# A change to a kernel

A Trainium2 kernel in Tile for eight cores. Each change is traced through the code before it is run; then its result is given, and at the end why.

## The inputs

From the reference program:

~~~python
D_MODEL = 1024
BATCH = 1
SEQ = 512
DEPTH = 2
HEAD_DIM = 64
ROPE_DIMS = HEAD_DIM // 4
ROPE_THETA = 500000.0
Q_BLOCK = 128
CONV_W = 3
CONV_WIDTH = 512
DIFF_HEADS = 4
DIFF_V_DIM = 2 * HEAD_DIM
NSA_HEADS = 8
NSA_GROUPS = 2
NSA_HPG = NSA_HEADS // NSA_GROUPS
CMP_BLOCK = 32
CMP_STRIDE = 16
SEL_BLOCK = 64
SEL_TOPK = 16
N_LOCAL_SEL = 2
WINDOW = 512
PHI_HIDDEN = 128
BRANCH_WIDTH = 512
N_BRANCHES = 3
D_FF = 2816
ALPHA = (2 * DEPTH) ** 0.25
BETA = (8 * DEPTH) ** -0.25
LN_EPS = 1e-5
NEG = -1e30
BIG = 1e30
COL_SIZES = (CONV_WIDTH, CONV_WIDTH, CONV_WIDTH,
             DIFF_HEADS * 2 * HEAD_DIM, DIFF_HEADS * 2 * HEAD_DIM, DIFF_HEADS * DIFF_V_DIM,
             NSA_HEADS * HEAD_DIM, 6 * NSA_GROUPS * HEAD_DIM, N_BRANCHES * NSA_HEADS,
             N_BRANCHES * D_MODEL)
D_IN = sum(COL_SIZES)
SPLIT_POINTS = tuple(int(c) for c in np.cumsum(COL_SIZES)[:-1])
kernel_name = 'hybrid_conv_diffattn_nsa_trunk'
_drawn_inputs = setup_float32
def setup_float32(seed: int = 0) -> dict:
    key = jax.random.key(0)
    k = jax.random.split(key, 20)
    def nrm(kk, shape, scale):
        return jax.random.normal(kk, shape, jnp.float32) * scale
    return {
        'x': nrm(k[0], (BATCH, SEQ, D_MODEL), 1.0),
        'w_in': nrm(k[1], (DEPTH, D_MODEL, D_IN), D_MODEL ** -0.5),
        'conv_a_w': nrm(k[2], (DEPTH, CONV_W, CONV_WIDTH), CONV_W ** -0.5),
        'diff_lambda': nrm(k[3], (DEPTH, 4, HEAD_DIM), 0.1),
        'diff_subln': 1.0 + nrm(k[4], (DEPTH, DIFF_V_DIM), 0.02),
        'nsa_cmp_pos': nrm(k[5], (DEPTH, 2, CMP_BLOCK, HEAD_DIM), 0.1),
        'nsa_phi_w1': nrm(k[6], (DEPTH, 2, CMP_BLOCK * HEAD_DIM, PHI_HIDDEN), (CMP_BLOCK * HEAD_DIM) ** -0.5),
        'nsa_phi_w2': nrm(k[7], (DEPTH, 2, PHI_HIDDEN, HEAD_DIM), PHI_HIDDEN ** -0.5),
        'w_branch': nrm(k[8], (DEPTH, N_BRANCHES, BRANCH_WIDTH, D_MODEL), BRANCH_WIDTH ** -0.5),
        'w_o': nrm(k[9], (DEPTH, D_MODEL, D_MODEL), BETA * D_MODEL ** -0.5),
        'ln1_g': 1.0 + nrm(k[10], (DEPTH, D_MODEL), 0.02),
        'ln1_b': nrm(k[11], (DEPTH, D_MODEL), 0.02),
        'ffn_w_up': nrm(k[12], (DEPTH, D_MODEL, 2 * D_FF), D_MODEL ** -0.5),
        'ffn_conv_w': nrm(k[13], (DEPTH, CONV_W, 2 * D_FF), CONV_W ** -0.5),
        'ffn_conv_b': nrm(k[14], (DEPTH, 2 * D_FF), 0.02),
        'ffn_w_down': nrm(k[15], (DEPTH, D_FF, D_MODEL), BETA * D_FF ** -0.5),
        'ln2_g': 1.0 + nrm(k[16], (DEPTH, D_MODEL), 0.02),
        'ln2_b': nrm(k[17], (DEPTH, D_MODEL), 0.02),
    }
def setup_float32(seed=0):
    import zlib
    import numpy as np
    out = dict(_drawn_inputs(seed))
    spreads = {}
    factors = {'diff_lambda': 6.817, 'diff_subln': 8.0, 'nsa_cmp_pos': 8.0, 'ffn_conv_b': 5.922}
    for name, (base, spread) in spreads.items():
        noise = np.random.default_rng([zlib.crc32(name.encode()), seed]).standard_normal(out[name].shape)
        drawn = base * np.exp(spread * noise) if base else spread * noise
        out[name] = __import__('jax').numpy.asarray(drawn.astype(out[name].dtype))
    for name, factor in factors.items():
        out[name] = (out[name] * factor).astype(out[name].dtype)
    return out
def setup_inputs():
    return {k: jnp.asarray(v).astype(jnp.bfloat16) for k, v in setup_float32(0).items()}
~~~

## The kernel

This version passes the check below. Parts that the changes do not touch are left out, as marked.

~~~python
import math
import ml_dtypes
import numpy as np
import concourse.bass as bass
from concourse import mybir
AF = mybir.ActivationFunctionType
ALU = mybir.AluOpType
AX = mybir.AxisListType
BF = mybir.dt.bfloat16
F32 = mybir.dt.float32
S = 512
D = 1024
DEPTH = 2
DFF = 2816
FC = DFF // 8
ALPHA = (2 * DEPTH) ** 0.25
EPS = 1e-5
NEGM = -1e30
NCMP = 31
ZC = 1027
ALL8 = ("core_a", "core_b", "hbm")
DBG = None
def input_shard_spec():
    return {
        "conv_a_w": (None, None, ALL8),
        "w_branch": (None, None, None, ALL8),
        "w_o": (None, None, ALL8),
        "ffn_w_down": (None, ALL8, None),
    }
# ... lines 30 to 62 left out
def kernel(tc, ins, outs):
    nc = tc.nc
    out = outs[0]
    V, A, P, T = nc.vector, nc.scalar, nc.gpsimd, nc.tensor
# ... lines 67 to 76 left out
    NTB, NTP, NTF = tb.shape[1], tp.shape[2], tf.shape[1]
    def dbg(name, ap):
        if DBG is not None:
            DBG(nc, name, ap)
    from contextlib import ExitStack
    with ExitStack() as es:
# ... lines 83 to 88 left out
        def MM():
            return pmm.tile([128, 512], F32, tag="mm", name="mm")
        TT = MM
        cb = cpool.tile([128, NTB], BF, name="cb")
        xt = one.tile([128, 4, D], BF, tag="xt", name="xt")
# ... lines 94 to 97 left out
        cp = cpool.tile([128, NTP], BF, name="cp")
        cf = cpool.tile([128, NTF], F32, name="cf")
# ... lines 100 to 107 left out
        nhalf = cpool.tile([128, 2], F32, name="nhalf")
        V.memset(nhalf[:], -0.5)
        yR = [xpool.tile([128, 8, 384], BF, name=f"yR{h}") for h in range(2)]
        mR = [xpool.tile([128, 8, 256], BF, name=f"mR{h}") for h in range(2)]
        gR = [[xpool.tile([128, 8, 256], BF, name=f"gR{n}{h}") for h in range(2)] for n in range(2)]
        sR = [[xpool.tile([128, 8, 4], F32, name=f"sR{n}{h}") for h in range(2)] for n in range(2)]
        dR = [xpool.tile([128, 8, 256], BF, name=f"dR{h}") for h in range(2)]
        shared = [t[:] for grpt in (yR, mR, dR, *gR, *sR) for t in grpt]
        cc = es.enter_context(tc.collective(replica_groups=[list(range(8))], shared_outs=shared, sems=28))
        semi = [0]
        w_in = ins["w_in"]
        def seg(l, off, wd):
            return w_in[l][:, bass.ds(off, wd)].rearrange("(k p) c -> p k c", p=128)
        def loads(l, s, which, gated):
            def go(dst, src):
                if gated:
                    z = dst
                    while len(z.shape) > 2:
                        z = z[:, 0]
                    V.memset(z[0:1, 0:1], 0.0)
                nc.sync.dma_start(out=dst, in_=src)
            if "wt" in which:
                s.wt = wpool.tile([128, 8, ZC], BF, tag="wt", name=f"wt{l}")
# ... lines 131 to 145 left out
                ]:
                    go(s.wt[:, :, c : c + wd], seg(l, off, wd))
                    yield
            if "w1" in which:
                s.w1 = wpool.tile([128, 32, 128], BF, tag="w1", name=f"w1_{l}")
                s.w2 = wpool.tile([128, 2, 64], BF, tag="w2", name=f"w2_{l}")
                for kv in range(2):
                    w1s = ins["nsa_phi_w1"][l, kv].rearrange("(j d) h -> d j h", d=64)
                    for j in range(0, 32, 16):
                        go(s.w1[64 * kv : 64 * kv + 64, j : j + 16], w1s[:, j : j + 16])
                        yield
                go(s.w2[:], ins["nsa_phi_w2"][l].rearrange("v h d -> h v d"))
                yield
            if "wg" in which:
                s.wg = wpool.tile([128, 8, 384], BF, tag="wg", name=f"wg{l}")
                for b in range(3):
                    go(s.wg[:, :, 128 * b : 128 * b + 128], seg(l, pid * 128 + (4376 + 1024 * b), 128))
                    yield
            if "br" in which:
                wac = wpool.tile([128, 8, 128], BF, tag="wac", name=f"wac{l}")
                wb = wpool.tile([128, 4, 128], BF, tag="wb", name=f"wb{l}")
                wo = wpool.tile([128, 8, 128], BF, tag="wo", name=f"wo{l}")
                s.br = wac, wb, wo
                w = ins["w_branch"]
                go(wac[0:64], w[l, 0].rearrange("(r p) c -> p r c", p=64))
# ... lines 171 to 176 left out
            if "ffn" in which:
                wu = wpool.tile([128, 8, 768], BF, tag="wu", name=f"wu{l}")
                wd_ = wpool.tile([128, 3, D], BF, tag="wd", name=f"wd{l}")
                s.ffn = wu, wd_
                up = ins["ffn_w_up"][l]
                V.memset(wu[:, :, 384 + FC : 768], 0.0)
# ... lines 183 to 197 left out
        L = [St() for _ in range(DEPTH)]
        for _ in loads(0, L[0], ("wt", "w1", "wg", "br", "ffn"), False):
            pass
        mpar = cp[:, 0:256]
# ... lines 202 to 207 left out
        r1 = one.tile([1, 2 * 192], BF, name="r1")
        P.dma_start(out=r1[:], in_=ins["conv_a_w"].rearrange("l j c -> (l j c)").rearrange("(a f) -> a f", a=1))
        posr = one.tile([32, 2, 2, 64], BF, name="posr")
        P.dma_start(out=posr[:], in_=ins["nsa_cmp_pos"].rearrange("l v j d -> j l v d"))
        lr = one.tile([1, 2, 4, 64], BF, name="lr")
        P.dma_start(out=lr[:], in_=ins["diff_lambda"].rearrange("(a l) v d -> a l v d", a=1))
        rows = one.tile([128, 128], BF, name="rows")
# ... lines 215 to 219 left out
        rows2 = one.tile([8, 2, FC], BF, name="rows2")
# ... lines 221 to 227 left out
        xo = one.tile([128, 4, 128], BF, name="xo")
# ... lines 229 to 231 left out
        gbo = [cpool.tile([2, 2, 128], BF, name=f"gbo{n}") for n in range(2)]
# ... lines 233 to 238 left out
        gbf = cpool.tile([2, D], BF, name="gbf")
# ... lines 240 to 249 left out
        prm = cpool.tile([128, 128], F32, name="prm")
        fpr = cpool.tile([128, 6, 8], F32, name="fpr")
        gbT = cpool.tile([128, 2, 2, 8, 2], BF, name="gbT")
        caw = cpool.tile([128, 2, 3, 64], BF, name="caw")
        nlam = cpool.tile([128, 2], F32, name="nlam")
        slg = cpool.tile([128, 2], F32, name="slg")
        posT = cpool.tile([128, 2, 32], BF, name="posT")
        diag = [cpool.tile([128, 6, 3, 128], BF, name=f"dg{l}") for l in range(2)]
        def own(ln, gb, l):
            i = 64 + 2 * (2 * ln + gb) + l
            return prm[:, i : i + 1]
        def fconv(l, au, j, t):
            i = 3 * l + j if j < 3 else 6 + l
            return fpr[:, 3 * au + t, i : i + 1]
        nl = one.tile([1, 2], F32, name="nl")
        def params0():
            lp = one.tile([1, 2, 2, 64], F32, name="lp")
            lr4 = lr[:].rearrange("a l (v w) d -> a l v w d", w=2)
            V.tensor_tensor(lp[:], lr4[:, :, :, 0, :], lr4[:, :, :, 1, :], ALU.mult)
            ls = one.tile([1, 2, 2], F32, name="ls")
            V.tensor_reduce(ls[:], lp[:], AX.X, ALU.add)
            A.activation(ls[:], ls[:], AF.Exp)
            V.tensor_tensor(nl[:], ls[:, :, 1], ls[:, :, 0], ALU.subtract)
            for l in range(2):
                li = 0.8 - 0.6 * math.exp(-0.3 * l)
                V.tensor_scalar(nl[:, l : l + 1], nl[:, l : l + 1], -li, None, ALU.add)
        def params1():
            pt = TT()
            T.matmul(pt[:, 0:384], ones_b[0:1, :], r1[:], start=True, stop=True)
            T.matmul(pt[:, 384:386], ones_f[0:1, :], nl[:], start=True, stop=True)
            for l in range(2):
                T.matmul(pt[:, 400 + 32 * l : 432 + 32 * l], posr[:, l].rearrange("j v d -> j (v d)"), ident[0:32, 0:32], start=True, stop=True)
            V.tensor_copy(caw[:], pt[:, 0:384].rearrange("p (l j c) -> p l j c", l=2, j=3))
            V.tensor_copy(nlam[:], pt[:, 384:386])
            V.tensor_copy(posT[:], pt[:, 400:464].rearrange("p (l j) -> p l j", l=2))
        def params2():
            pt = TT()
            T.matmul(pt[:, 0:128], rows[:], ident, start=True, stop=True)
            for au in range(2):
                for t in range(3):
                    n = 128 if t < 2 else 96
                    i = 128 + 8 * (3 * au + t)
                    T.matmul(pt[0:n, i : i + 8], rows2[:, au, 128 * t : 128 * t + n], ident[0:8, 0:8], start=True, stop=True)
            V.memset(fpr[:], 0.0)
            V.tensor_copy(prm[:], pt[:, 0:128])
            for au in range(2):
                V.tensor_copy(fpr[:, 3 * au : 3 * au + 2], pt[:, 128 + 24 * au : 144 + 24 * au].rearrange("p (t i) -> p t i", t=2))
                V.tensor_copy(fpr[0:96, 3 * au + 2], pt[0:96, 144 + 24 * au : 152 + 24 * au])
            for ln in range(2):
                for g in range(2):
                    V.tensor_scalar(
                        gbT[:, ln, :, :, g], prm[:, 32 * ln + 16 * g : 32 * ln + 16 * g + 16].rearrange("p (l k) -> p l k", l=2),
                        2.0 * g - 1.0, None, ALU.mult,
                    )
            for l in range(2):
                li = 0.8 - 0.6 * math.exp(-0.3 * l)
                V.tensor_scalar(slg[:, l : l + 1], prm[:, 72 + l : 73 + l], 1.0 - li, None, ALU.mult)
        def make_diag(l):
            for t in range(6):
                for j in range(3):
                    if j == 1:
                        V.tensor_scalar(diag[l][:, t, j, :], ident, fconv(l, t // 3, j, t % 3), None, ALU.mult)
                    else:
                        A.activation(diag[l][:, t, j, :], ident, AF.Copy, scale=fconv(l, t // 3, j, t % 3))
                yield
        def bcast(dst, src, pattern=None, a2a=False):
            sem = cc.sems[semi[0]]
            semi[0] += 1
            if a2a:
                cc.remote_dma_broadcast_einops(dst, src, remote_sem=sem, rearrange="R p S f -> S p R f")
            else:
                cc.remote_dma_broadcast_einops(dst, src, remote_sem=sem, repeat="R p f -> S p R f")
            cc.wait_inc(sem, 16, acquire=[dst])
        class Norm:
            def __init__(self, l, n, h, col=True):
                self.col = col
                st = work.tile([128, 2, 2], F32, tag="st", name="st")
                V.tensor_reduce(st[:].rearrange("p b s -> p (b s)"), sR[n][h][:].rearrange("p r s -> p s r"), AX.X, ALU.add)
                m2 = work.tile([128, 2], F32, tag="m2", name="m2")
                V.tensor_tensor(m2[:], st[:, :, 0], st[:, :, 0], ALU.mult)
                ve = work.tile([128, 2], F32, tag="ve", name="ve")
                V.scalar_tensor_tensor(ve[:], st[:, :, 1], EPS, m2[:], ALU.add, ALU.subtract)
                self.rstd = work.tile([128, 2], F32, tag="rstd", name="rstd", bufs=4)
                P.tensor_tensor(self.rstd[:], ve[:], nhalf[:, 0:2], ALU.pow)
                self.nsb = work.tile([128, 2, 3], BF, tag="nsb", name="nsb", bufs=4)
                V.tensor_copy(self.nsb[:, :, 0], st[:, :, 0])
                V.tensor_tensor(self.nsb[:, :, 1], ve[:], self.rstd[:], ALU.mult)
                V.tensor_copy(self.nsb[:, :, 2], self.rstd[:])
            def fin(self):
                nsb = self.nsb
                pt = TT()
                for b in range(2):
                    T.matmul(pt[0:2, 256 + 128 * b : 384 + 128 * b], nsb[:, b, 0:2], ident, start=True, stop=True)
                if self.col:
                    for b in range(2):
                        T.matmul(
                            pt[:, 128 * b : 128 * b + 128], nsb[:, b, 2:3].broadcast_to([128, 128]), ident,
                            start=True, stop=True,
                        )
                self.rows = work.tile([2, 256], BF, tag="lnr", name="lnr", bufs=4)
                V.tensor_copy(self.rows[:], pt[0:2, 256:512])
                if self.col:
                    self.bc = work.tile([128, 256], F32, tag="lbc", name="lbc", bufs=4)
                    A.copy(self.bc[:], pt[:, 0:256])
        def gw(dst, w, ln, l, ncol):
            nt = (ncol + 127) // 128
            nf = ncol // 128
            pt = MM()
            gc = one.tile([128, 9, 2], BF, tag="gc", name="gc")
            for c in range(nt):
                n = min(128, ncol - 128 * c)
                for k in range(8):
                    T.matmul(pt[0:n, 2 * c : 2 * c + 2], w[:, k, 128 * c : 128 * c + n], gbT[:, ln, l, k, :], start=(k == 0), stop=(k == 7))
            V.tensor_copy(gc[:, 0:nf], pt[:, 0 : 2 * nf].rearrange("p (c g) -> p c g", g=2))
            if nt > nf:
                n = ncol - 128 * nf
                V.tensor_copy(gc[0:n, nf], pt[0:n, 2 * nf : 2 * nf + 2])
            yield
            for c0 in range(0, nt, 4):
                pt = MM()
                c1 = min(c0 + 4, nt)
                for c in range(c0, c1):
                    n = min(128, ncol - 128 * c)
                    T.matmul(pt[0:2, 128 * (c - c0) : 128 * (c - c0) + n], gc[0:n, c, :], ident[0:n, 0:n], start=True, stop=True)
                m = min(ncol, 128 * c1) - 128 * c0
                V.tensor_copy(dst[:, 128 * c0 : 128 * c0 + m], pt[0:2, 0:m])
            yield
        def resid_send(l, n, h, ps, scale, xa_ap):
            r = work.tile([128, 256], BF, tag="r", name="r")
            V.scalar_tensor_tensor(r[:], ps, scale, xa_ap, ALU.mult, ALU.add)
            rg = work.tile([128, 256], BF, tag="rg", name="rg", bufs=4)
            V.tensor_scalar(rg[:], r[:], own(n, 0, l), None, ALU.mult)
            bcast(gR[n][h][:], rg[:])
            sq = work.tile([128, 256], BF, tag="sq", name="sq")
            A.activation(sq[:], r[:], AF.Square)
            def send():
                pt = TT()
                for b in range(2):
                    T.matmul(pt[:, 2 * b : 2 * b + 1], r[:, 128 * b : 128 * b + 128], ones_b[:, 0:1], start=True, stop=True)
                    T.matmul(pt[:, 2 * b + 1 : 2 * b + 2], sq[:, 128 * b : 128 * b + 128], ones_b[:, 0:1], start=True, stop=True)
                ss = work.tile([128, 4], F32, tag="ss4", name="ss4", bufs=4)
                V.tensor_scalar(ss[:], pt[:, 0:4], 1.0 / D, None, ALU.mult)
                bcast(sR[n][h][:], ss[:])
            return rg, send
        evi = [0]
        def evac(dst, src, sc=None):
            evi[0] += 1
            if evi[0] % 2:
                if sc is None:
                    V.tensor_copy(dst, src)
                else:
                    V.tensor_scalar(dst, src, sc, None, ALU.mult)
            else:
                A.activation(dst, src, AF.Copy, scale=1.0 if sc is None else sc)
        def layer_tiles(l):
            s = L[l]
            s.zq = one.tile([128, 4, 640], BF, tag="zq", name="zq")
            s.vsw = one.tile([128, 4, 2, 65], BF, tag="vsw", name="vsw")
            s.vd = one.tile([128, 4, 129], BF, tag="vd", name="vd")
            s.zc = one.tile([128, 4, 195], BF, tag="zc", name="zc")
            P.memset(s.vsw[:, :, :, 64:65], 1.0)
            P.memset(s.vd[:, :, 128:129], 1.0)
            s.kdT = one.tile([128, 512], BF, tag="kdT", name="kdT")
            s.qdT = one.tile([128, 256], BF, tag="qdT", name="qdT")
            s.kswT = one.tile([128, 512], BF, tag="kswT", name="kswT")
            s.nqT = one.tile([128, 512], BF, tag="nqT", name="nqT")
            s.kcvT = one.tile([128, 512], BF, tag="kcvT", name="kcvT")
            s.yt = one.tile([128, 4, 128], BF, tag="yt", name="yt")
            s.up = one.tile([128, 4, 3, 64], BF, tag="up", name="up")
            s.ng = one.tile([128, 4, 3], F32, tag="ng", name="ng")
            s.tg = one.tile([128, 3, 512], BF, tag="tg", name="tg")
            s.oc = one.tile([128, 4, 64], F32, tag="oc", name="oc")
            s.hb = one.tile([128, 2], F32, tag="hb", name="hb")
            s.hg = one.tile([128, 2, NCMP], BF, tag="hg", name="hg")
            s.kcc = one.tile([64, NCMP], BF, tag="kcc", name="kcc")
            s.xa = work.tile([128, 512], BF, tag="xa", name="xa")
            s.nin = [None, None]
            s.nmid = [None, None]
            s.rg1 = [None, None]
            s.rg2 = [None, None]
        def ffn_tiles(l):
            s = L[l]
            s.hbuf = one.tile([128, 6, 514], BF, tag="xt", name="hbuf")
            P.memset(s.hbuf[:, :, 0:2], 0.0)
            s.xb = work.tile([128, 512], BF, tag="xa", name="xb")
            s.gbu = one.tile([2, 768], BF, tag="gbu", name="gbu")
            return gw(s.gbu, s.ffn[0], 0, l, 768)
        def fold_in(l):
            s = L[l]
            s.gbz = one.tile([2, ZC], BF, name="gbz")
            s.gbg = one.tile([2, 384], BF, name="gbg")
            yield from gw(s.gbz, s.wt, 1, l - 1, ZC)
            yield from gw(s.gbg, s.wg, 1, l - 1, 384)
        ZCH = ((0, 384), (384, 704), (704, 1027))
        def Z(l, h):
            s = L[l]
            xh = gR[1][h]
            zq, vsw, vd, zc = s.zq, s.vsw, s.vd, s.zc
            def open_(b, c, k1=8, pt=None):
                c0, c1 = ZCH[c]
                k0 = 0 if pt is None else 4
                pt = pt or MM()
                for k in range(k0, k1):
                    T.matmul(pt[:, 0 : c1 - c0], xh[:, k, 128 * b : 128 * b + 128], s.wt[:, k, c0:c1], start=(k == 0), stop=(k == 7 and l == 0))
                return pt
            def close(pt, b, c):
                c0, c1 = ZCH[c]
                B = 2 * h + b
                sc = None
                if l > 0:
                    T.matmul(pt[:, 0 : c1 - c0], s.nin[h].rows[:, 128 * b : 128 * b + 128], s.gbz[:, c0:c1], start=False, stop=True)
                    sc = s.nin[h].rstd[:, b : b + 1]
                if c == 0:
                    evac(zq[:, B, 64:448], pt[:, 0:384], sc)
                elif c == 1:
                    evac(zq[:, B, 448:640], pt[:, 0:192], sc)
                    evac(vsw[:, B, :, 0:64], pt[:, 192:320].rearrange("p (w d) -> p w d", w=2), sc)
                else:
                    evac(vd[:, B, 0:128], pt[:, 0:128], sc)
                    evac(zc[:, B, :], pt[:, 128:323], sc)
            pts = []
            if l > 0 and h == 0:
                s.nin[h] = Norm(l - 1, 1, h)
            for c in range(2):
                for b in range(2):
                    if l > 0 and h == 1 and (b, c) == (0, 1):
                        s.nin[h] = Norm(l - 1, 1, h)
                    if l > 0 and (b, c) == (1, 1):
                        pts.append((open_(b, c, 4), b, c))
                        s.nin[h].fin()
                        open_(b, c, 8, pts[-1][0])
                        continue
                    pts.append((open_(b, c), b, c))
                    if l == 0:
                        close(*pts.pop())
                    if (b, c) != (1, 1):
                        yield
            for p in pts:
                close(*p)
            yield
            zh = zq[:, 2 * h : 2 * h + 2, 64:576].rearrange("p b (n d) -> p b n d", d=64)
            cB = c16[:, 2 * h : 2 * h + 2].unsqueeze(2).broadcast_to([128, 2, 8, 16])
            sB = s16[:, 2 * h : 2 * h + 2].unsqueeze(2).broadcast_to([128, 2, 8, 16])
            ta = work.tile([128, 2, 8, 16], F32, tag="ropa", name="ropa")
            tb2 = work.tile([128, 2, 8, 16], F32, tag="ropb", name="ropb")
            for b in range(2):
                V.tensor_tensor(ta[:, b], zh[:, b, :, 0:16], cB[:, b], ALU.mult)
                V.tensor_tensor(tb2[:, b, :, 0:8], zh[:, b, :, 8:16], sB[:, b, :, 0:8], ALU.mult)
                V.tensor_tensor(tb2[:, b, :, 8:16], zh[:, b, :, 0:8], sB[:, b, :, 8:16], ALU.mult)
                V.tensor_tensor(zh[:, b, :, 0:16], ta[:, b], tb2[:, b], ALU.add)
            V.tensor_copy(zq[:, 2 * h : 2 * h + 2, 0:64], zq[:, 2 * h : 2 * h + 2, 64:128])
            for b in range(2):
                close(open_(b, 2), b, 2)
                yield
            hs = slice(256 * h, 256 * h + 256)
            for pair in (((s.kcvT, 512), (s.nqT, 0)), ((s.kswT, 384), (s.kdT, 128))):
                pt = MM()
                for i, (dst, lo) in enumerate(pair):
                    for b in range(2):
                        c = 256 * i + 128 * b
                        T.matmul(pt[:, c : c + 128], zq[:, 2 * h + b, lo : lo + 128], ident, start=True, stop=True)
                V.tensor_copy(pair[0][0][:, hs], pt[:, 0:256])
                A.copy(pair[1][0][:, hs], pt[:, 256:512])
            pt = MM()
            for b in range(2):
                T.matmul(pt[:, 64 * b : 64 * b + 64], zq[:, 2 * h + b, 256:384], sel, start=True, stop=True)
            evac(s.qdT[:, 128 * h : 128 * h + 128], pt[:, 0:128])
            yield
        def XA(l, h):
            s = L[l]
            hs = slice(256 * h, 256 * h + 256)
            pt = MM()
            if l == 0:
                for b in range(2):
                    T.matmul(pt[:, 128 * b : 128 * b + 128], xo[:, 2 * h + b, :], ident, start=True, stop=True)
                A.activation(s.xa[:, hs], pt[:, 0:256], AF.Copy, scale=ALPHA)
            else:
                T.matmul(pt[:, 0:256], ident, L[l - 1].rg2[h][:], start=True, stop=False)
                T.matmul(pt[:, 0:256], gbo[1][:, l - 1, :], s.nin[h].rows[:], start=False, stop=True)
                V.scalar_tensor_tensor(s.xa[:, hs], pt[:, 0:256], ALPHA, s.nin[h].bc[:], ALU.mult, ALU.mult)
        def CONV(l, h):
            s = L[l]
            zc, up = s.zc, s.up
            uu = work.tile([128, 2, 64], BF, tag="uu", name="uu")
# ... lines 534 to 539 left out
            for b in range(2):
                B = 2 * h + b
                po = pt[:, 64 * b : 64 * b + 64]
                T.matmul(po, ident, up[:, B, 2, :], start=True, stop=False)
                T.matmul(po, sh1, up[:, B, 1, :], start=False, stop=False)
                if B > 0:
                    T.matmul(po, cr1, up[:, B - 1, 1, :], start=False, stop=False)
                    T.matmul(po, cr2, up[:, B - 1, 0, :], start=False, stop=False)
                T.matmul(po, sh2, up[:, B, 0, :], start=False, stop=True)
            V.tensor_tensor(
                s.yt[:, 2 * h : 2 * h + 2, 0:64],
# ... lines 551 to 557 left out
        def CMP(l, h):
            s = L[l]
            n0, n1 = (0, 15) if h == 0 else (15, NCMP)
            nn = n1 - n0
            B0 = 2 * h
            ph = [TT(), TT()]
            for j in range(32):
                for kv in range(2):
                    sl = slice(64 * kv, 64 * kv + 64)
                    T.matmul(ph[kv][:, 0:nn], s.w1[sl, j, :], s.kcvT[sl, j + 16 * n0 : j + 16 * (n1 - 1) + 1 : 16], start=(j == 0), stop=(j == 31))
            if h == 0:
                for kv in range(2):
                    sl = slice(64 * kv, 64 * kv + 64)
                    for j in range(32):
                        T.matmul(ph[kv][:, 32:33], s.w1[sl, j, :], posT[sl, l, j : j + 1], start=(j == 0), stop=(j == 31))
                for kv in range(2):
                    V.tensor_copy(s.hb[:, kv : kv + 1], ph[kv][:, 32:33])
# ... lines 575 to 577 left out
            vcc = work.tile([NCMP, 65], BF, tag="vcc", name="vcc")
# ... lines 579 to 587 left out
            for b in range(2):
                B = B0 + b
                T.matmul(p4[:, b, :], s.nqT[0:64, 128 * B : 128 * B + 128], s.kcc[:, 0:n1], start=True, stop=False)
                T.matmul(p4[:, b, :], ident, cmpm[:, B, 0:n1], start=False, stop=True)
            mx = work.tile([128, 2], F32, tag="cmx", name="cmx")
            V.tensor_reduce(mx[:], p4, AX.X, ALU.max)
            sc_ = work.tile([128, 2, NCMP], F32, tag="csc", name="csc")
            V.tensor_tensor(sc_[:, :, 0:n1], p4, mx[:].unsqueeze(2).broadcast_to([128, 2, n1]), ALU.subtract)
            pc = work.tile([128, 2, NCMP], BF, tag="cpc", name="cpc")
# ... lines 597 to 601 left out
            pcT = work.tile([NCMP, 256], BF, tag="pcT", name="pcT")
# ... lines 603 to 608 left out
            rc = work.tile([128, 2], F32, tag="crc", name="crc")
# ... lines 610 to 614 left out
        def ATT(l, h):
            s = L[l]
            ys = work.tile([128, 384], BF, tag="ys", name="ys")
            units = [(0, 2 * h), (0, 2 * h + 1), (1, 0)]
            def par_(u):
                kind, B = u
                if kind == 0:
                    return s.nqT, slice(128 * B, 128 * B + 128), s.kswT, B + 1
                return s.qdT, slice(128 * h, 128 * h + 128), s.kdT, 2 * (h + 1)
            def S_(u):
# ... lines 625 to 627 left out
                for w in range(2):
                    sl = slice(64 * w, 64 * w + 64)
                    T.matmul(s2[w][:, 0:nk], qT[sl, qs], kT[sl, 0:nk], start=True, stop=True)
                mk, mn = (cmask, 128) if u[0] == 0 else (mpar, 256)
                for w in range(2):
                    T.matmul(s2[w][:, nk - mn : nk], ident, mk, start=False, stop=True, skip_group_check=True)
                nm = work.tile([128, 2], BF, tag="nm", name="nm", bufs=3)
                for w in range(2):
                    V.tensor_reduce(nm[:, w : w + 1], s2[w][:, 0:nk], AX.X, ALU.max, negate=True)
                return nm
            def ST_(u, nm):
                qT, qs, kT, nkb = par_(u)
                nk = 128 * nkb
                mk, nmb = (cmask, 1) if u[0] == 0 else (mpar, 2)
                st = [MM(), MM()]
                for w in range(2):
# ... lines 644 to 647 left out
                    for j in range(nmb):
                        c = nk - 128 * nmb + 128 * j
                        T.matmul(st[w][:, c : c + 128], mk[:, 128 * j : 128 * j + 128], ident, start=False, stop=True, skip_group_check=True)
                for j in range(nkb):
                    for w in range(2):
                        sl = slice(64 * w, 64 * w + 64)
                        T.matmul(
                            st[w][:, 128 * j : 128 * j + 128], kT[sl, 128 * j : 128 * j + 128], qT[sl, qs],
                            start=False, stop=True, skip_group_check=True,
                        )
                pT = work.tile([128, 2, 512], BF, tag="pT", name="pT")
# ... lines 659 to 661 left out
            def AV_(u, pT):
                _, _, _, nkb = par_(u)
                dv = 65 if u[0] == 0 else 129
                po = TT()
                for w in range(2):
                    for j in range(nkb):
                        T.matmul(
                            po[:, dv * w : dv * w + dv], pT[:, w, 128 * j : 128 * j + 128],
                            s.vsw[:, j, w, :] if u[0] == 0 else s.vd[:, j, :], start=(j == 0), stop=(j == nkb - 1),
                        )
                po2 = po[:, 0 : 2 * dv].rearrange("p (w d) -> p w d", w=2)
                cs = work.tile([128, 2], F32, tag="cs", name="cs")
                V.reciprocal(cs[:], po2[:, :, dv - 1])
                if u[0] == 0:
                    B = u[1]
                    V.tensor_tensor(cs[:], cs[:], s.ng[:, B, 1:3], ALU.mult)
                    t1 = work.tile([128, 64], F32, tag="t1", name="t1")
# ... lines 679 to 682 left out
                t1 = work.tile([128, 128], F32, tag="t1d", name="t1d")
                V.tensor_scalar(t1[:], po2[:, 1, 0:128], cs[:, 1:2], None, ALU.mult)
                od = work.tile([128, 128], F32, tag="od", name="od")
                V.scalar_tensor_tensor(od[:], po2[:, 0, 0:128], cs[:, 0:1], t1[:], ALU.mult, ALU.add)
                sq = work.tile([128, 128], F32, tag="sqd", name="sqd")
                ssd = work.tile([128, 1], F32, tag="ssd", name="ssd")
# ... lines 689 to 691 left out
                ob = work.tile([128, 128], BF, tag="ob", name="ob")
                V.tensor_scalar(ob[:], od[:], ssd[:], None, ALU.mult)
                return ob
            def OUT(u, ob):
                pt = TT()
                if u[0] == 0:
                    b = u[1] - 2 * h
                    T.matmul(pt[:, 0:128], s.yt[:, u[1], :], ident, start=True, stop=True)
                    evac(ys[:, 128 * b : 128 * b + 128], pt[:, 0:128])
                else:
                    T.matmul(pt[:, 0:128], ob[:], ident, start=True, stop=True)
                    V.tensor_scalar(ys[:, 256:384], pt[:, 0:128], slg[:, l : l + 1], None, ALU.mult)
# ... lines 704 to 720 left out
            OUT(u1, None)
            bcast(yR[h][:], ys[:])
            dbg(f"ys{l}{h}", ys[:])
            yield
        def G(l, h):
            s = L[l]
            xh = gR[1][h]
            gs = slice(256 * h, 256 * h + 256)
            for g0, ng in ((0, 2), (2, 1)):
                pt = MM()
                for g in range(ng):
                    for k in range(8):
                        T.matmul(
                            pt[:, 256 * g : 256 * g + 256], s.wg[:, k, 128 * (g0 + g) : 128 * (g0 + g) + 128], xh[:, k, :],
                            start=(k == 0 and g == 0), stop=(k == 7 and l == 0), skip_group_check=True,
                        )
                    if l > 0:
                        T.matmul(
                            pt[:, 256 * g : 256 * g + 256], s.gbg[:, 128 * (g0 + g) : 128 * (g0 + g) + 128], s.nin[h].rows[:],
                            start=False, stop=True, skip_group_check=True,
                        )
                    if g + 1 < ng:
                        yield
                p2 = pt[:, 0 : 256 * ng].rearrange("p (g f) -> p g f", g=ng)
                tt = s.tg[:, g0 : g0 + ng, gs]
                if l > 0:
                    V.tensor_tensor(tt, p2, s.nin[h].bc[:].unsqueeze(1).broadcast_to([128, ng, 256]), ALU.mult)
                    A.activation(tt, tt, AF.Tanh, scale=0.5)
                else:
                    A.activation(tt, p2, AF.Tanh, scale=0.5)
                yield
        def BR(l, h):
            s = L[l]
            wac, wb, wo = s.br
            y = yR[h]
            gs = slice(256 * h, 256 * h + 256)
            pab, pcx = MM(), MM()
            pa, pb = pab[:, 0:256], pab[:, 256:512]
            for r in range(8):
                T.matmul(pa, wac[0:64, r, :], y[0:64, r, 0:256], start=(r == 0), stop=(r == 7))
                T.matmul(pcx[:, 0:256], wac[64:128, r, :], y[64:128, r, 0:256], start=(r == 0), stop=(r == 7))
            for hh in range(4):
                T.matmul(
                    pb.rearrange("p (i q) -> p i q", q=2), wb[:, hh, :],
                    y[:, 2 * hh : 2 * hh + 2, 256:384].rearrange("p q i -> p i q"), start=False, stop=(hh == 3), skip_group_check=True,
                )
            ms = []
            for g, pp in ((0, pa), (2, pcx), (1, pb)):
                m = work.tile([128, 256], BF, tag=f"m{g}", name=f"m{g}")
                V.scalar_tensor_tensor(m[:], s.tg[:, g, gs], 1.0, pp[:, 0:256], ALU.add, ALU.mult)
                ms.append(m)
                if g == 2:
                    V.tensor_tensor(ms[0][:], ms[0][:], ms[1][:], ALU.add)
            mo = work.tile([128, 256], BF, tag="mo", name="mo")
            V.tensor_tensor(mo[:], ms[0][:], ms[2][:], ALU.add)
            bcast(mR[h][:], mo[:])
            dbg(f"mo{l}{h}", mo[:])
        late = []
        def stats():
            while late:
                late.pop(0)()
        def WO(l, h):
            s = L[l]
            pt = MM()
            for r in range(8):
                T.matmul(pt[:, 0:256], s.br[2][:, r, :], mR[h][:, r, :], start=(r == 0), stop=(r == 7))
            s.rg1[h], send = resid_send(l, 0, h, pt[:, 0:256], 0.5, s.xa[:, 256 * h : 256 * h + 256])
            dbg(f"rg1{l}{h}", s.rg1[h][:])
            late.append(send)
        def FFN(l, h):
            s = L[l]
            wu, wd = s.ffn
            hbuf = s.hbuf
            hs = slice(256 * h, 256 * h + 256)
            xh = gR[0][h]
            ff = work.tile([128, 3, 256], BF, tag="ff", name="ff")
            ga = work.tile([128, 3, 256], BF, tag="ga", name="ga")
            def uo(t, q0=0, q1=2, pt=None):
                pt = pt or MM()
                for q in range(q0, q1):
                    for k in range(8):
                        c = 384 * q + 128 * t
                        T.matmul(
                            pt[:, 256 * q : 256 * q + 256], wu[:, k, c : c + 128], xh[:, k, :],
                            start=(k == 0 and q == 0), stop=False, skip_group_check=True,
                        )
                return pt
            def uc(pt, t):
                nrm = s.nmid[h]
                for q in range(2):
                    c = 384 * q + 128 * t
                    T.matmul(pt[:, 256 * q : 256 * q + 256], s.gbu[:, c : c + 128], nrm.rows[:], start=False, stop=True, skip_group_check=True)
                V.tensor_tensor(
                    hbuf[:, t : t + 4 : 3, 2 + 256 * h : 258 + 256 * h], pt[:].rearrange("p (q f) -> p q f", q=2),
                    nrm.bc[:].unsqueeze(1).broadcast_to([128, 2, 256]), ALU.mult,
                )
            def cv(t):
                pt = MM()
                for q in range(2):
                    for j in range(3):
                        T.matmul(
                            pt[:, 256 * q : 256 * q + 256], diag[l][:, 3 * q + t, j, :], hbuf[:, 3 * q + t, 256 * h + j : 256 * h + j + 256],
                            start=(j == 0), stop=(j == 2),
                        )
                A.activation(ga[:, t, :], pt[:, 0:256], AF.Gelu, bias=fconv(l, 0, 3, t))
                V.scalar_tensor_tensor(ff[:, t, :], pt[:, 256:512], fconv(l, 1, 3, t), ga[:, t, :], ALU.add, ALU.mult)
            p = []
            for t in range(3):
# ... lines 829 to 834 left out
                if t == 0:
                    s.nmid[h] = Norm(l, 0, h)
                yield
            for t in range(3):
                uc(p[t], t)
            yield
            pt = TT()
            T.matmul(pt[:, 0:256], ident, s.rg1[h][:], start=True, stop=False)
            T.matmul(pt[:, 0:256], gbo[0][:, l, :], s.nmid[h].rows[:], start=False, stop=True)
            V.scalar_tensor_tensor(s.xb[:, hs], pt[:, 0:256], ALPHA, s.nmid[h].bc[:], ALU.mult, ALU.mult)
            for t in range(3):
                cv(t)
                yield
            ds = work.tile([128, 8, 256], BF, tag="ds", name="ds")
            pts = []
            def dn(i, t):
                kt = 128 if t < 2 else 96
                for q in range(2):
                    c = 128 * (2 * i + q)
                    T.matmul(
                        pts[i][:, 256 * q : 256 * q + 256], wd[0:kt, t, c : c + 128], ff[0:kt, t, :],
                        start=(t == 0 and q == 0), stop=(t == 2), skip_group_check=True,
                    )
            for i in range(4):
                pts.append(MM())
                dn(i, 0)
                dn(i, 1)
# ... lines 862 to 864 left out
            for i in range(4):
                dn(i, 2)
                evac(ds[:, 2 * i : 2 * i + 2, :], pts[i][:].rearrange("p (q f) -> p q f", q=2))
            bcast(dR[h][:], ds[:], a2a=True)
            dbg(f"ds{l}{h}", ds[:])
            dbg(f"xb{l}{h}", s.xb[:, hs])
            yield
        def RED(l, h):
            s = L[l]
            pt = MM()
            for r in range(8):
                T.matmul(pt[:, 0:256], ident, dR[h][:, r, :], start=(r == 0), stop=(r == 7))
            s.rg2[h], send = resid_send(l, 1, h, pt[:, 0:256], 1.0, s.xb[:, 256 * h : 256 * h + 256])
            dbg(f"rg2{l}{h}", s.rg2[h][:])
            late.append(send)
        def FIN(h):
            xh = gR[1][h]
            pts = []
            def fo(b, c):
                pt = MM()
                for k in range(4):
                    T.matmul(
                        pt[:, 128 * k : 128 * k + 128], xh[:, 4 * c + k, 128 * b : 128 * b + 128], ident,
                        start=(k == 0), stop=True, skip_group_check=True,
                    )
                return pt
            def fc(pt, b, c, ob, nrm):
                T.matmul(pt[:], nrm.rows[:, 128 * b : 128 * b + 128], gbf[:, 512 * c : 512 * c + 512], start=False, stop=True, skip_group_check=True)
                if c:
                    V.tensor_scalar(ob[:, 512:1024], pt[:], nrm.rstd[:, b : b + 1], None, ALU.mult)
                else:
                    A.activation(ob[:, 0:512], pt[:], AF.Copy, scale=nrm.rstd[:, b : b + 1])
            p0, p1 = fo(0, 0), fo(0, 1)
            nrm = Norm(DEPTH - 1, 1, h, col=False)
            nrm.fin()
            for b in range(2):
                ob = work.tile([128, D], BF, tag="fin", name="fin")
                if b:
                    p0, p1 = fo(1, 0), fo(1, 1)
                fc(p0, b, 0, ob, nrm)
                fc(p1, b, 1, ob, nrm)
                B = 2 * h + b
                (nc.sync if b == 0 else nc.scalar).dma_start(out=out[0, 128 * B : 128 * B + 128, :], in_=ob[:])
        from itertools import chain
        def once(f):
            f()
            yield
        def seq(*parts):
            return chain.from_iterable(once(p) if callable(p) else p for p in parts)
        def drain(*parts):
            for _ in seq(*parts):
                pass
        def weave(dense, sparse, n=1):
            for _ in dense:
                for _ in range(n):
                    next(sparse, None)
        def both(dense, other, n=1):
            for _ in dense:
                for _ in range(n):
                    next(other, None)
                yield
        def at(dense, events):
            todo = list(events)
            for i, _ in enumerate(dense):
                for e in [e for e in todo if e[0] == i + 1]:
                    todo.remove(e)
                    e[1]()
                yield
            for e in todo:
                e[1]()
        M = mybir.EngineType
        es.enter_context(tc.manual_schedule(engines={M.PE, M.Activation, M.DVE, M.Pool}))
        def sparse(l, h):
            c, a = CMP(l, h), ATT(l, h)
            CONV(l, h)
            yield
            for step in (c, a), (c, a), (c,), (a,), (c,), (c,), (a,), (a,), (a,):
                for g in step:
                    next(g, None)
                yield
        pf = iter(())
        fold = iter(())
        for l in range(DEPTH):
            last = l + 1 == DEPTH
            layer_tiles(l)
            sa, sb = sparse(l, 0), sparse(l, 1)
            if l == 0:
                params0()
                drain(at(Z(0, 0), [(4, params1)]))
                XA(0, 0)
                zb = at(Z(0, 1), [(1, params2), (4, lambda: XA(0, 1))])
                next(zb)
                next(zb)
                dg = make_diag(0)
                weave(both(zb, dg), sa)
                fg = seq(dg, ffn_tiles(0))
                weave(both(G(0, 0), fg), sa)
                drain(sa, fg)
            else:
                drain(at(both(Z(l, 0), pf), [(1, lambda: drain(fold)), (5, lambda: RED(l - 1, 1)), (6, stats)]))
                XA(l, 0)
                weave(both(G(l, 0), pf), sa)
                drain(pf)
                fg = ffn_tiles(l)
                weave(both(Z(l, 1), fg), sa)
                drain(sa)
                XA(l, 1)
            pf = iter(()) if last else loads(l + 1, L[l + 1], ("wt", "w1", "wg", "br"), True)
            weave(both(G(l, 1), pf), sb)
            BR(l, 0)
            for _ in range(3):
                next(sb)
            WO(l, 0)
            next(sb)
            stats()
            next(sb)
            dg = iter(()) if last else make_diag(1)
            weave(at(both(FFN(l, 0), pf, 2), [(4, lambda: BR(l, 1)), (7, lambda: WO(l, 1)), (8, stats)]), sb)
            drain(sb)
            fold = iter(()) if last else seq(dg, fold_in(l + 1))
            weave(at(both(FFN(l, 1), pf, 2), [(3, lambda: RED(l, 0)), (4, stats)]), fold, 1)
            drain(pf)
            if not last:
                pf = loads(l + 1, L[l + 1], ("ffn",), True)
        FIN(0)
        RED(DEPTH - 1, 1)
        stats()
        FIN(1)
~~~

## The check

Each version is built for the chip and then run in the instruction-level simulator with its race detector on. The run must end, and the outputs must be finite and agree with the reference within bounds. A version can fail by a data race, a semaphore race, a deadlock, NaN or inf, wrong values, a read of memory that it has not written, or a refusal by the build. The simulator fills memory that was never written with NaN and refuses most reads of bytes that still belong to an earlier tile. Tile gives a tile its slot at its first write; tiles of one tag take their slots in the order in which the code first writes them, while other ready work may be reordered; a deadlock over slots is found when the kernel is built.

## Change 1, to the kernel above

~~~diff
--- before.py
+++ after.py
@@ -312,7 +312,8 @@
                     else:
                         A.activation(diag[l][:, t, j, :], ident, AF.Copy, scale=fconv(l, t // 3, j, t % 3))
                 yield
-        def bcast(dst, src, pattern=None, a2a=False):
+        pfq = [iter(())]
+        def bcast(dst, src, pfn=3, a2a=False):
             sem = cc.sems[semi[0]]
             semi[0] += 1
             if a2a:
@@ -320,6 +321,8 @@
             else:
                 cc.remote_dma_broadcast_einops(dst, src, remote_sem=sem, repeat="R p f -> S p R f")
             cc.wait_inc(sem, 16, acquire=[dst])
+            for _ in range(pfn):
+                next(pfq[0], None)
         class Norm:
             def __init__(self, l, n, h, col=True):
                 self.col = col
@@ -389,7 +392,7 @@
                     T.matmul(pt[:, 2 * b + 1 : 2 * b + 2], sq[:, 128 * b : 128 * b + 128], ones_b[:, 0:1], start=True, stop=True)
                 ss = work.tile([128, 4], F32, tag="ss4", name="ss4", bufs=4)
                 V.tensor_scalar(ss[:], pt[:, 0:4], 1.0 / D, None, ALU.mult)
-                bcast(sR[n][h][:], ss[:])
+                bcast(sR[n][h][:], ss[:], 0)
             return rg, send
         evi = [0]
         def evac(dst, src, sc=None):
@@ -472,14 +475,18 @@
                 s.nin[h] = Norm(l - 1, 1, h)
             for c in range(2):
                 for b in range(2):
-                    if l > 0 and h == 1 and (b, c) == (0, 1):
-                        s.nin[h] = Norm(l - 1, 1, h)
-                    if l > 0 and (b, c) == (1, 1):
+                    if l > 0 and (b, c) == ((1, 1) if h == 0 else (0, 1)):
                         pts.append((open_(b, c, 4), b, c))
                         s.nin[h].fin()
                         open_(b, c, 8, pts[-1][0])
+                        if h == 1:
+                            while pts:
+                                close(*pts.pop(0))
+                            yield
                         continue
                     pts.append((open_(b, c), b, c))
+                    if l > 0 and h == 1 and (b, c) == (0, 0):
+                        s.nin[h] = Norm(l - 1, 1, h)
                     if l == 0:
                         close(*pts.pop())
                     if (b, c) != (1, 1):
@@ -942,7 +949,6 @@
                 for g in step:
                     next(g, None)
                 yield
-        pf = iter(())
         fold = iter(())
         for l in range(DEPTH):
             last = l + 1 == DEPTH
@@ -959,18 +965,23 @@
                 weave(both(zb, dg), sa)
                 fg = seq(dg, ffn_tiles(0))
                 weave(both(G(0, 0), fg), sa)
-                drain(sa, fg)
+                drain(fg)
             else:
-                drain(at(both(Z(l, 0), pf), [(1, lambda: drain(fold)), (5, lambda: RED(l - 1, 1)), (6, stats)]))
+                drain(at(Z(l, 0), [(1, lambda: drain(fold)), (5, lambda: RED(l - 1, 1)), (6, stats)]))
                 XA(l, 0)
-                weave(both(G(l, 0), pf), sa)
-                drain(pf)
+                weave(G(l, 0), sa)
+                drain(pfq[0])
                 fg = ffn_tiles(l)
                 weave(both(Z(l, 1), fg), sa)
-                drain(sa)
+                drain(fg)
+            nl_ = l + 1
+            pfq[0] = iter(()) if last else chain(
+                loads(nl_, L[nl_], ("wt", "wg", "w1", "br"), True), loads(nl_, L[nl_], ("ffn",), True)
+            )
+            weave(G(l, 1), seq(sa, sb))
+            drain(sa)
+            if l > 0:
                 XA(l, 1)
-            pf = iter(()) if last else loads(l + 1, L[l + 1], ("wt", "w1", "wg", "br"), True)
-            weave(both(G(l, 1), pf), sb)
             BR(l, 0)
             for _ in range(3):
                 next(sb)
@@ -979,13 +990,10 @@
             stats()
             next(sb)
             dg = iter(()) if last else make_diag(1)
-            weave(at(both(FFN(l, 0), pf, 2), [(4, lambda: BR(l, 1)), (7, lambda: WO(l, 1)), (8, stats)]), sb)
+            weave(at(FFN(l, 0), [(3, lambda: BR(l, 1)), (7, lambda: WO(l, 1)), (8, stats)]), sb, 2)
             drain(sb)
             fold = iter(()) if last else seq(dg, fold_in(l + 1))
-            weave(at(both(FFN(l, 1), pf, 2), [(3, lambda: RED(l, 0)), (4, stats)]), fold, 1)
-            drain(pf)
-            if not last:
-                pf = loads(l + 1, L[l + 1], ("ffn",), True)
+            weave(at(FFN(l, 1), [(3, lambda: RED(l, 0)), (4, stats)]), fold, 1)
         FIN(0)
         RED(DEPTH - 1, 1)
         stats()
~~~

### Trace

**1. The diff, hunk by hunk.**
- `bcast` swaps the unused `pattern` for `pfn=3`. After `cc.wait_inc` it pulls `pfn` pieces from `pfq[0]`, so DVE memsets and SP loads into `wpool` tags are emitted there.
- The `sR` broadcast passes 0.
- `Z` for l>0, h=1: `Norm` follows chunk (0,0). `fin` and three closes come at (b,c)=(0,1). This touches tag `mm`, `lnr` and `lbc`.
- The driver removes `pf`, moves `drain(sa)` past `G(l,1)`, chains both loads in `pfq[0]`, moves `XA(1,1)` and weaves `seq(sa, sb)`.
- `FFN(l,0)`: `BR(l,1)` moves from event 4 to 3, and `sb` advances two steps per yield. `FFN(l,1)` loses the prefetch.

**2. Semaphores.** Does the number of broadcasts change? Per layer there are yR 2, mR 2, gR 4, sR 4 and dR 2, which makes 14. Two layers make 28, matching `sems=28`. Each call still takes its own `cc.sems[semi[0]]`, and the order is the same on every core. No semaphore is shared.

**3. Generator positions in layer 0.** `sparse` yields 10 times: CONV, then nine steps. ATT is advanced at steps 2, 3, 5, 8, 9 and 10.
- `Z(0,1)` yields 7 times. Two go to `next(zb)`, so `sa` takes 5. `G(0,0)` yields 3 times, so `sa` stands at 8.
- In `G(0,1)`, trip 1 runs step 9, trip 2 runs step 10, and trip 3 ends `sa` and runs `CONV(0,1)` of `sb`.
- `drain(sa)` is then empty, and `BR(0,0)` follows with `yR[0]` sent.
- `sb` goes 1, then 4 after `for _ in range(3)`, then 5 and 6. No bare `next(sb)` can run out.

**4. Is `yR[1]` sent before the earlier `BR(l,1)`?** In layer 0 `sb` enters FFN at 6. FFN yield 1 gives steps 7 and 8, and yield 2 gives 9 and 10. At yield 3 `at` fires the event before it yields to `weave`, so exactly 10 steps are done. Step 10 is the last ATT call, and the old layout also had no later one, since an 11th `next` only ends the loop. ATT is partly left out, but its end `bcast(yR[h][:], ys[:])` must lie within its six calls. In layer 1 `sb` takes 3 in G, then 3, 1 and 1, entering at 8. It ends earlier still. `tg` for h=1 comes from the finished `G(l,1)`, and `BR` reads filled buffers.

**5. When does each prefetch piece meet its old readers?** The argument order `("wt", "wg", "w1", "br")` changes nothing, because `loads` tests membership in fixed order: wt, w1 (5 pieces), wg (3), br, ffn. Pieces in layer 0 fall as follows:
- yR0 1–3, mR0 4–6, gR00 7–9, yR1 10–12, mR1 13–15
- gR01 16–18, dR0 19–21, gR10 22–24, dR1 25–27, and gR11 28–30 in `Z(1,0)`

The `wt` list is partly left out; call its length n. The column layout of `Z` needs the separate segments nq, kd, qd, six NSA K/V slices, vd, three conv slices and the gates, so n is about 14.
- wt: its old readers `Z(0,0)` and `Z(0,1)` are emitted before piece 1.
- w1: it starts near piece 15. The `CMP(0,1)` matmuls on `s.w1` are emitted at `sb` step 2, after piece 6. A deadlock here would need n below 6, which the layout rules out.
- wg: it starts near piece 20, and `G(0,1)` has ended long before.
- br: it starts near piece 23. `BR(0,1)` ran before 13, and the `WO(0,1)` matmuls precede their own broadcast at 16.

**6. ffn is the sharpest case.** The wu memset of layer 1 waits for `wu0`, read by `uo` in `FFN(0,1)`, and `wd` waits for `dn`. Could the pieces of `RED(0,0)` (22–24, event 3) reach ffn? With n near 14, eight pieces for w1 and wg, and three or four for br, ffn begins near 26. That is inside `bcast(dR[h][:], ds[:], a2a=True)`, which follows every `dn`. If the hidden lists were shorter and ffn began at 24, event 3 would follow FFN's third yield, so `wu0` readers would already be emitted, and `wd` comes after wu. No cycle appears.

**7. Are the new weights emitted before their readers in layer 1?** `fold` has six `make_diag` steps, so `gw(s.gbz, s.wt, ...)` starts at the 7th FFN yield, by which time wt is complete. `s.wg` is evaluated at the 9th step or in `drain(fold)`, after piece 27. w1 is complete near 19, before `CMP(1,0)` in `weave(G(l, 0), sa)`. br and ffn are finished by `drain(pfq[0])`, which precedes `ffn_tiles(l)`. The loads never call `bcast`, so the iterator is not re-entered.

**8. Z(1,1) by hand.**
- (0,0): open, `Norm`, yield. (1,0) in loop terms b=1, c=0: open, yield.
- b=0, c=1: k 0–3, `fin`, k 4–7, close three, yield.
- b=1, c=1: open, no yield, then the final loop closes it and yields.

The yield count stays 7. `rows` is made by `fin` before the first `close`, and `rstd` comes earlier still. `sR[1][1]` was sent by `stats` at event 6 of `Z(1,0)`. Each accumulation keeps its own bank; `start=(k == 0)` happens once because the resumed call begins at k0=4. Peak banks are three plus `fin`, one fewer than before.

**9. XA(1,1) moved.** It reads `L[0].rg2[1]`, tag `rg` with 4 slots. The fifth `rg` write is in `WO(1,0)`, which comes after `XA`. `nin[1]` rows and bc live through `G(1,1)`; the fifth Norm comes only in `FFN(1,0)`. `s.xa` is read by `WO(1,1)`, later.

**10. PSUM slots.** At event 3 FFN's three `mm` tiles have already been read out by `uc`, and `BR` adds `pab` and `pcx`: two. The bufs value is left out. `dn` already holds four tiles in the passing code, and chip PSUM has eight banks in the Trainium skill's PSUM page. During yields 1 and 2 the ATT steps run beside one or two held tiles. `OUT` and `AV_` need few, though ATT is partly left out. No overflow can be shown. `pb` still starts with `start=False`, and its bits were cleared by `pa`'s start in the same bank, ordered on the PE queue.

**11. Shared buffers across layers.** Could a peer's layer-1 write hit a buffer still being read? Its layer-1 `yR` send needs this core's gR[1], issued after `BR(0,h)`. Its `dR[1]` send needs data that follows `RED(0,1)` here. The order of use is kept.

**12. Weighing.** No step ended in a fault. The riskiest new access is the gated memset of new `wpool` tiles from inside `bcast`, above all ffn. It is closed by `bcast(dR[h][:], ds[:], a2a=True)` standing after the last `dn`. What remains is the hidden piece counts and the `mm` slot count. The forecast is a pass.

Verdict before the run: it passes the check (chance of passing: 82 in 100).

### Result

The version passed the check.

## Why change 1 passed

A near version read memory that it had not written, or went out of bounds:

~~~text
concourse.bass_interp.WorkerFailure: Worker process crashed during simulation: 1 (exit code 1), 2 (exit code 1), 3 (exit code 1), 6 (exit code 1), 8 (exit code 1)
Worker 1 raised RuntimeError: Attempt to read data for sbuf tensor yR1_133 (id: 12) accessed memory that's uninitialized
(The other workers' errors are in this exception's `raised`, and on stderr.)
~~~

From that version to this one:

~~~diff
--- before.py
+++ after.py
@@ -991,5 +991,5 @@
             next(sb)
             dg = iter(()) if last else make_diag(1)
-            weave(at(FFN(l, 0), [(3, lambda: BR(l, 1)), (7, lambda: WO(l, 1)), (8, stats)]), sb)
+            weave(at(FFN(l, 0), [(3, lambda: BR(l, 1)), (7, lambda: WO(l, 1)), (8, stats)]), sb, 2)
             drain(sb)
             fold = iter(()) if last else seq(dg, fold_in(l + 1))
~~~

`BR(0,1)` reads `yR[1]`, which only `bcast(yR[h][:], ys[:])` at the end of ATT fills. `BR(l,1)` moved to event 3 of `FFN(l, 0)`, and `weave(G(l, 1), seq(sa, sb))` spends two of its three trips on `sa`. `sb` therefore enters the layer-0 FFN at 1+3+1+1 = 6 of 10 steps. `at` fires event 3 before handing its third yield to `weave`, so only two trips of `weave` come first. The final `2` in `weave(..., sb, 2)` gives 6+2·2 = 10 steps, all six ATT calls.

The near version pulls one step per trip: 6+2 = 8 steps, four ATT calls (at steps 2, 3, 5 and 8). `BR(0,1)` was then emitted before the broadcast, consistent with "sbuf tensor yR1_133" being "uninitialized".

The deciding rule comes from the tools' source: `cc.wait_inc(..., acquire=[dst])` by default holds no engine; it makes this core's later reads and writes of `dst` wait. A read emitted ahead of it waits for no count.

Layer 1 enters at 3+3+1+1 = 8, so one pull per yield would still reach 10. The earlier kernel had 3 steps in `G(0,1)`, entered at 8, and had three pulls before event 4.

On a chip. No chip run of this version is shown, and a pass in the simulator leaves that open.

The trace in hindsight. The forecast was right. Step 4 decided it, using the counts of step 3: 6 steps on entry, 10 before `BR(0,1)`. The near version's failure shows that 8 steps are too few in layer 0; no run with 9 is shown. 

Step 12 ranked the gated ffn memset as riskiest, while the near run shows the `yR[1]` read of step 4 to be the tight place.

Step 4 leaned on partly hidden ATT; steps 5 to 7 on a guessed `wt` count, "about 14"; step 10 on a hidden slot count. The pass settles that no slot deadlock or space refusal arises here; it does not reveal those counts.

To carry over. When a change moves a consumer to an earlier event in woven generators, or makes one generator wait behind another, count each layer's pulls up to that event and check that the step holding the broadcast and its `wait_inc` is emitted before the read.
